# A change to a kernel

A Trainium2 kernel in raw Bass. Each change is traced through the code before it is run; then its result is given, and at the end why.

## The inputs

From the reference program:

~~~python
D_MODEL = 1024
BATCH = 1
SEQ = 512
DEPTH = 1
EPS = 1e-6
N_SUB = 3
D_FF = 2816
CHUNK = 64
HG_HEADS = 4
HG_DK = 128
HG_DV = 128
HG_QK = HG_HEADS * HG_DK
HG_WIDTH = HG_HEADS * HG_DV
GLA_HEADS = 4
GLA_DK = 64
GLA_DV = 128
GLA_K = GLA_HEADS * GLA_DK
GLA_V = GLA_HEADS * GLA_DV
GLA_RANK = 16
GLA_NORMALIZER = 16.0
IN_SPLITS = (HG_QK, HG_QK, HG_WIDTH, HG_WIDTH,
             GLA_K, GLA_K, GLA_V, GLA_V, GLA_RANK,
             D_MODEL, D_MODEL)
IN_WIDTH = sum(IN_SPLITS)
IN_OFFSETS = tuple(int(o) for o in np.cumsum(IN_SPLITS)[:-1])
kernel_name = 'hybrid_hgrn2_gla_macaron_adaln'
_drawn_inputs = setup_inputs
def setup_inputs(seed: int = 0) -> dict:
    key = jax.random.key(seed)
    ks = jax.random.split(key, 20)
    D = D_MODEL
    def w(k, shape, fan_in, s=1.0):
        return jax.random.normal(k, shape, jnp.float32) * (s * fan_in ** -0.5)
    return {
        'x': jax.random.normal(ks[0], (BATCH, SEQ, D), jnp.float32),
        'c': jax.random.normal(ks[1], (BATCH, D), jnp.float32),
        'w_ada': w(ks[2], (DEPTH, D, N_SUB * 3 * D), D, 0.5),
        'b_ada': 0.02 * jax.random.normal(ks[3], (DEPTH, N_SUB * 3 * D), jnp.float32),
        'norm_gains': 1.0 + 0.02 * jax.random.normal(ks[4], (DEPTH, N_SUB, D), jnp.float32),
        'ffn1_w_in': w(ks[5], (DEPTH, D, 2 * D_FF), D),
        'ffn1_w_down': w(ks[6], (DEPTH, D_FF, D), D_FF),
        'w_in_mix': w(ks[7], (DEPTH, D, IN_WIDTH), D),
        'w_gk_up': w(ks[8], (DEPTH, GLA_RANK, GLA_K), GLA_RANK),
        'b_gk_up': 0.1 * jax.random.normal(ks[9], (DEPTH, GLA_K), jnp.float32),
        'lb_logits': 0.5 * jax.random.normal(ks[10], (DEPTH + 1, HG_QK), jnp.float32),
        'hg_norm': 1.0 + 0.02 * jax.random.normal(ks[11], (DEPTH, HG_DV), jnp.float32),
        'gla_norm': 1.0 + 0.02 * jax.random.normal(ks[12], (DEPTH, GLA_DV), jnp.float32),
        'w_up_hg': w(ks[13], (DEPTH, HG_WIDTH, D), HG_WIDTH),
        'w_up_gla': w(ks[14], (DEPTH, GLA_V, D), GLA_V),
        'w_out': w(ks[15], (DEPTH, D, D), D),
        'ffn2_w_in': w(ks[16], (DEPTH, D, 2 * D_FF), D),
        'ffn2_w_down': w(ks[17], (DEPTH, D_FF, D), D_FF),
        'final_norm': 1.0 + 0.02 * jax.random.normal(ks[18], (D,), jnp.float32),
    }
def setup_inputs(seed=0):
    import zlib
    import numpy as np
    out = dict(_drawn_inputs(seed))
    spreads = {}
    factors = {'b_ada': 3.137,
     'norm_gains': 8.0,
     'b_gk_up': 8.0,
     'lb_logits': 8.0,
     'hg_norm': 8.0,
     'gla_norm': 8.0,
     'final_norm': 2.906}
    for name, (base, spread) in spreads.items():
        noise = np.random.default_rng([zlib.crc32(name.encode()), seed]).standard_normal(out[name].shape)
        drawn = base * np.exp(spread * noise) if base else spread * noise
        out[name] = __import__('jax').numpy.asarray(drawn.astype(out[name].dtype))
    for name, factor in factors.items():
        out[name] = (out[name] * factor).astype(out[name].dtype)
    return out
~~~

## The kernel

This version passes the check below. Parts that the changes do not touch are left out, as marked.

~~~python
from contextlib import ExitStack
import concourse.bass as bass
from concourse import mybir
def trunk_program(nc, x, c, w_ada, b_ada, norm_gains, ffn1_w_in, ffn1_w_down, w_in_mix, w_gk_up, b_gk_up,
                  lb_logits, hg_norm, gla_norm, w_up_hg, w_up_gla, w_out, ffn2_w_in, ffn2_w_down,
                  final_norm, out):
    F32, F32R, BF16, I8 = mybir.dt.float32, mybir.dt.float32r, mybir.dt.bfloat16, mybir.dt.int8
    ACT, ALU = mybir.ActivationFunctionType, mybir.AluOpType
    ds = bass.ds
    P = 128
    T = x.shape[1]
    D = x.shape[2]
    DB = D // P
    TT = T // P
    FF = ffn1_w_down.shape[1]
    FB = FF // P
    CW = 256
    NP = FF // CW
# ... lines 19 to 23 left out
    AW = 512
# ... lines 25 to 30 left out
    N_F1IN = 0
    N_F1DOWN = N_F1IN + 2 * NP
    N_MIX = N_F1DOWN + 11
    MIX = [("hf", HF, 0), ("hq", HQ, 0), ("vh", HI, 0), ("gh", HG, 0), ("hf", HF, 1), ("hq", HQ, 1),
# ... lines 35 to 41 left out
    for j, (kind, _, half) in enumerate(MIX):
# ... lines 43 to 45 left out
    with ctx:
        def sb(name, shape, dt=F32):
            return ctx.enter_context(nc.sbuf_tensor(name, shape, dt))
        def sem(name):
            return ctx.enter_context(nc.semaphore(name))
        X = sb("X", [P, DB, T])
# ... lines 52 to 54 left out
        S = sb("S", [P, T])
        PT = sb("PT", [P, 124])
        PST = sb("PST", [124, P])
        MOD = sb("MOD", [P, 9 * DB])
        AV = sb("AV", [P, 4, DB])
# ... lines 60 to 62 left out
        ONES = sb("ONES", [P, P])
# ... lines 64 to 78 left out
        H_BYTES = DB * T * 4
        ARENA = 106496
        arena = sb("arena", [P, (ARENA + 2 * H_BYTES) // 4])
        base = arena_offset(nc, arena)
        def place(name, shape, offset, dt=F32):
            return nc.alloc_sbuf_tensor_at(name, shape, dt, offset=base + offset)
        HO = ARENA
        HH = place("HH", [P, DB, T], HO, F32R)
        HL = place("HL", [P, DB, T], HO + H_BYTES, F32R)
# ... lines 88 to 90 left out
        NT = 2 * FB * T * 4 - 8192
        TN = place("TN", [P, 2, T], NT)
        HFULL = place("HFULL", [P, 2, T], NT + 4096)
# ... lines 94 to 98 left out
        LWH = [place("LWH0", [P, LAST_K[0], CW], HO + 5 * 2048, F32R), place("LWH1", [P, LAST_K[1], CW], HO + 4 * 2048, F32R)]
        LWL = [place("LWL0", [P, LAST_K[0], CW], HO + H_BYTES + 5 * 2048, F32R),
               place("LWL1", [P, LAST_K[1], CW], HO + H_BYTES + 4 * 2048, F32R)]
        ADAW = [place(f"ADAW{s}", [P, 2, AW], 94208 + 4096 * s) for s in range(2)]
        YF = [place(f"YF{s}", [P, T], 94208 + 2048 * s) for s in range(2)]
        ACC = place("ACC", [P, AW], 102400)
        ADA0 = place("ADA0", [P, 2, DB, 2, AW], 0)
# ... lines 106 to 111 stand in the diff
        CHG = place("CHG", [P, HEADS, T], 16384)
        VHG = place("VHG", [P, TT, 512], 24576)
        QGL = place("QGL", [P, 2, T], 32768)
        KGL = place("KGL", [P, 2, T], 36864)
        CGL = place("CGL", [P, 2, T], 40960)
        VGL = place("VGL", [P, TT, 512], 45056)
        GO = place("GO", [P, 2 * HEADS, T], 53248)
        KP = place("KP", [P, 6, T], 69632)
        SC = place("SC", [P, TT * 640], 81920)
        QP = place("QP", [P, 6, T // 2], 92160)
# ... lines 122 to 130 left out
        PS = ctx.enter_context(nc.psum_tensor("PS", [P, 8, 512], F32))
# ... lines 132 to 142 left out
        consts = sem("consts")
        small_t, small_ready = sem("small_t"), sem("small_ready")
        cond_ready, lb_ready = sem("cond_ready"), sem("lb_ready")
# ... lines 146 to 151 stand in the diff
        low_hi, low_lo = sem("low_hi"), sem("low_lo")
        ada_in = [sem(f"ada_in{s}") for s in range(2)]
        ada_acc = sem("ada_acc")
        ada_red = sem("ada_red")
        mod_ready = sem("mod_ready")
        xready = sem("xready")
# ... lines 158 to 161 left out
        av_ready, t_ready = sem("av_ready"), sem("t_ready")
        h_hi, h_lo = sem("h_hi"), sem("h_lo")
        silu_done, umul_done = sem("silu_done"), sem("umul_done")
# ... lines 165 to 172 left out
        exps, prep = sem("exps"), sem("prep")
# ... lines 174 to 186 left out
        LEVELS = [64, 32, 16, 8, 4, 2]
# ... lines 188 to 192 left out
        def blocks(ap, size):
            return ap.rearrange("p (n b) -> p n b", b=size)
# ... lines 195 to 211 left out
                     (115, 116, 118, 119, 121, 125), (122, 123, 124, 126, 128, 131)]
        GK_AT = 80
# ... lines 214 to 225 stand in the diff
            return (2, 3) if j % 2 == 0 else (0, 1)
        small, row = [], 0
# ... lines 228 to 235 left out
        def _(sp):
            def load(n, nslot, dst_cols, src, wait=None):
                if wait is not None:
                    sp.wait_ge(unit_lo, wait)
                sp.dma_start(dst_cols, src).then_inc(raw_in[nslot], 16)
# ... lines 241 to 245 left out
            for t in range(TT):
                sp.dma_start(XST[:, t, :], xv[t * P:(t + 1) * P, :]).then_inc(x_in, 16)
# ... lines 248 to 253 left out
            def load_ada(acc, col):
                for j in range(4):
                    sp.wait_ge(ada_acc, acc + 2 * j - 2)
                    sp.dma_start(ADAW[j % 2][:, :, :], ada_rows[:, 2 * j:2 * j + 2, col]).then_inc(ada_in[j % 2], 16)
# ... lines 258 to 260 left out
            for n, col in ((0, 0), (1, FF)):
                sp.dma_start(raw(n)[:, 0:KH, :], cols(w1, col, 0, KH)).then_inc(low_in[n], 16)
            load_ada0(1)
            for n, col in ((0, 0), (1, FF)):
                sp.dma_start(raw(n)[:, KH:DB, :], cols(w1, col, KH, KH)).then_inc(raw_in[n], 16)
            def load_down(base_n, i, w):
                for q in range(2):
# ... lines 268 to 283 stand in the diff
                    sp.dma_start(LRAW[0][:, :, :], cols(ffn1_w_down[0], 3 * CW, 16, FB - 16)).then_inc(last_in, 16)
            wm = w_in_mix[0]
            for j, (kind, col, half) in enumerate(MIX):
# ... lines 287 to 289 left out
            for pair in range(DB // 2):
# ... lines 291 to 294 left out
                sp.wait_ge(unit_lo, n + 1)
                sp.dma_start(up[:, 0:4, :], cols(w_up_hg[0], CW * pair, 0, 4)).then_inc(raw_in[slot(n)], 16)
                sp.dma_start(up[:, 4:8, :], cols(w_up_gla[0], CW * pair, 0, 4)).then_inc(raw_in[slot(n)], 16)
                if pair == 1:
                    piece = NP + 6
                    sp.wait_ge(y_lo, 2 * HEADS)
# ... lines 301 to 304 left out
            sp.wait_ge(unit_done, N_END + 11)
            sp.dma_start(LRAW[1][:, :, :], cols(w_out[0], 3 * CW)).then_inc(last_in, 16)
# ... lines 307 to 312 left out
            for t in range(TT):
                sp.wait_ge(fin_v if t < 2 else fin_a, t % 2 + 1)
                sp.dma_start(out[0, t * P:(t + 1) * P, :], OUTT[:, t, :]).then_inc(out_dma, 16)
            sp.wait_ge(out_dma, 16 * TT)
        @block.gpsimd
        def _(pool):
# ... lines 319 to 324 left out
            def done(ins):
# ... lines 326 to 376 left out
        def _(pe):
            mm = nc.tensor.matmul
# ... lines 379 to 386 left out
            def unit(n, value, banks, ahi, alo, kb0=0, nk=DB, first=True, last=True, wait_h=None,
                     width=CW, before=None):
                pe.wait_ge(unit_lo, value)
                whi, wlo = weights(n, width)
                for k in range(nk):
                    if before is not None:
                        before(k)
                    if wait_h is not None:
                        pe.wait_ge(h_lo, wait_h + k + 1)
                    for m in range(max(width // P, 1)):
                        w = slice(m * P, min((m + 1) * P, width))
                        rows = w.stop - w.start
                        ins = three(PS[0:rows, banks[m], :], whi[:, k, w], wlo[:, k, w], ahi[:, kb0 + k, :],
                                    alo[:, kb0 + k, :], first and k == 0, last and k == nk - 1)
                ins.then_inc(unit_done, 1)
# ... lines 402 to 438 left out
            def half_sum(g, th):
                ps = PS[:, 7 - th, half_t(th)]
                if th == 0:
# ... lines 442 to 444 left out
                    mm(ps, ONES[:, :], SG[:, 1, half_t(th)], start=False, stop=True).then_inc(ssq_done, 1)
                else:
                    pe.wait_ge(sacc, SACC_LAST[g] + 10)
                    pe.wait_ge(mod_ready, NP + 5 + g)
                    mm(ps, ONES[:, :], S[:, half_t(th)], start=True, stop=True).then_inc(ssq_done, 1)
            def first_units(n0, banks, g):
                for th in range(2):
                    for u in range(2):
                        n = n0 + u
# ... lines 454 to 460 stand in the diff
                                w = slice(m * P, (m + 1) * P)
                                ins = three(PS[:, banks[u][m], half_t(th)], whi[:, k, w], wlo[:, k, w],
                                            HH[:, k, half_t(th)], HL[:, k, half_t(th)], k == 0, k == DB - 1)
                        if th:
                            ins.then_inc(unit_done, 1)
            def sum_squares(g):
                pe.wait_ge(sacc, 9 * g + 9)
                mm(PS[:, 7, :], ONES[:, :], S[:, :], start=True, stop=True).then_inc(ssq_done, 1)
# ... lines 469 to 471 left out
            pe.wait_ge(x_in, 16 * TT)
            def transpose_x(b):
                for t in range(TT):
                    ins = nc.tensor.transpose(PS[:, X0_BANK[b], t * P:(t + 1) * P], XST[:, t, b * P:(b + 1) * P],
# ... lines 476 to 483 stand in the diff
                ins.then_inc(tn_done, 1)
            def ada0_columns(half):
                return [(s, m, DB * s + 4 * half + m) for s in range(2) for m in range(4)]
            def ada0_reduce(half):
                pe.wait_ge(ada_acc, 16 * half + 16)
                for s, m, col in ada0_columns(half):
                    whole = not PE_TERMS[half]
                    ins = mm(PS[:, 6, col:col + 1], ACC0[half][:, AW * s + m * P:AW * s + (m + 1) * P],
                             ONES[:, 0:1], start=whole, stop=whole or (s, m) == (1, 3))
                ins.then_inc(ada_red, 2)
# ... lines 494 to 496 left out
            for k in PE_TERMS[0]:
                pe.wait_ge(ada0_in[k], 16)
                for j, (s, m, col) in enumerate(ada0_columns(0)):
                    mm(PS[:, 6, col:col + 1], ADA0[:, 0, k, s, m * P:(m + 1) * P], COND[:, k:k + 1],
# ... lines 501 to 513 stand in the diff
                for m in range(4):
                    ins = mm(PS[:, 6, m:m + 1], ACC[:, m * P:(m + 1) * P], ONES[:, 0:1], start=True, stop=True)
                ins.then_inc(ada_red, 1)
            def ada_reduce_at(at, acc, mod):
                def go(k):
                    if k == at:
                        ada_reduce(acc, mod)
                return go
            def first_pair():
                for n in range(2):
# ... lines 524 to 536 stand in the diff
                            ada0_reduce(1)
                        pe.wait_ge(h_lo, k + 1)
                        for m in range(2):
                            w = slice(m * P, (m + 1) * P)
                            three(PS[:, 2 * n + m, :], whi[:, k, w], wlo[:, k, w], HH[:, k, :], HL[:, k, :], k == 0, False)
                for n in range(2):
# ... lines 543 to 551 stand in the diff
                            ins = three(PS[:, 2 * n + m, :], whi[:, k, w], wlo[:, k, w], HH[:, k, :], HL[:, k, :], False,
                                        k == DB - 1)
                    ins.then_inc(unit_done, 1)
            def swiglu_in(base_n, which, with_ada, first=0):
                with pe.Fori(first, NP) as i:
                    for half in range(2):
                        n = base_n + half
                        if half == 0:
                            pe.wait_ge(silu_done, 1 + NP * which + i)
# ... lines 561 to 567 stand in the diff
                for piece, (kb0, nk) in enumerate(((0, 8), (8, 8), (16, FB - 16))):
                    if piece == 2:
                        pe.wait_ge(u_lo, 1 + NP * (which + 1))
                        pe.wait_ge(u_hi, NP * (which + 1))
                    if piece == 2 and q == 1:
                        unit_x(n0 + piece, value0 + piece, banks, UH, UL, kb0, nk, first=False)
                    else:
                        unit(n0 + piece, value0 + piece, banks, UH, UL, kb0, nk, first=piece == 0, last=piece == 2)
# ... lines 576 to 582 stand in the diff
            for pair in range(3):
# ... lines 584 to 590 stand in the diff
                pe.wait_ge(unit_lo, n + 1)
                whi, wlo = weights(n)
                for k in range(DB):
                    for m in range(2):
                        w = slice(m * P, (m + 1) * P)
                        for th in range(2):
                            ins = three(PS[:, 2 + 2 * th + m, half_t(th)], whi[:, k, w], wlo[:, k, w],
                                        UH[:, 8 * piece + k, half_t(th)], UL[:, 8 * piece + k, half_t(th)],
                                        piece == 0 and k == 0, False)
                ins.then_inc(unit_done, 1)
                if piece == 0:
                    ada_reduce(DB * (NP + 6), NP + 5)
            last_unit(0, UH, UL, 16, False, (1, 1, 0))
# ... lines 604 to 610 stand in the diff
                    pe.wait_ge(evac_v, a)
                if g == 2:
                    pe.wait_ge(near_done, 6 * a + 2)
                for j in range(2):
                    l = 2 * g + j
                    for t in range(TT):
                        ins = mm(PS[:, bank, 256 * j + 64 * t:256 * j + 64 * t + 64],
                                 KP[r, l, t * P:(t + 1) * P], QP[r, l, 64 * t:64 * t + 64], start=True, stop=True)
                ins.then_inc(score_done, 1)
            def score_diagonal(a):
# ... lines 621 to 623 left out
                for t in range(TT):
                    tok = slice(t * P, (t + 1) * P)
                    ins = mm(PS[:, 5, tok], k[r, tok], q[r, tok], start=True, stop=True)
# ... lines 627 to 633 stand in the diff
                    mm(PS[0:64, 6, 64 * t:64 * t + 64], KL[r, t * P:t * P + 64], QU[r, t * P + 64:(t + 1) * P],
                       start=True, stop=True)
                for j in range(2):
                    ins = mm(PS[:, 6, 256 + P * j:256 + P * (j + 1)], W256[r, 2 * j * P:(2 * j + 1) * P],
# ... lines 638 to 655 left out
            def head_norm(a):
                pe.wait_ge(sq_o, a + 1)
                pe.wait_ge(og_done, a + 1)
                mm(PS[:, 7, :], ONES[:, :], norm_in(a)[0], start=True, stop=True).then_inc(n_done, 1)
# ... lines 660 to 698 left out
            for pair in range(DB // 2):
                n = N_END + 3 * pair
                for b in range(2):
                    if pair == 0:
                        pe.wait_ge(mix_evac, len(MIX) - 1 + b)
                        unit(n + b, n + b + 1, (2 * b, 2 * b + 1), HH, HL,
                             before=lambda k: stages_at(8 * (len(MIX) + b) + k))
# ... lines 706 to 762 left out
        def _(act):
            A = nc.scalar.activation
            chain = [0]
            def self_wait(ins):
                chain[0] += 1
                ins.then_inc(act_self, 1)
                act.wait_ge(act_self, chain[0])
# ... lines 770 to 772 left out
            def split_hi(n, raw_val, done_val=None, size=UNIT):
# ... lines 774 to 776 left out
                A(WH[slot(n)][:, 0:size], RAW[slot(n)][:, 0:size], ACT.Copy).then_inc(unit_hi, 1)
            def down_size(piece):
                return (UNIT, UNIT, (FB - 16) * CW)[piece]
            def square(b, x_val, sq_free, ap=None):
                act.wait_ge(xready, x_val)
                act.wait_ge(sacc, sq_free)
                A(SG[:, b % 2, :], ap, ACT.Square).then_inc(sq_ready, 1)
            def rms(g):
                act.wait_ge(ssq_done, g + 1)
                A(RMS[:, :], PS[:, 7, :], ACT.Ln, bias=EPST[:, 0:1], scale=1.0 / D).then_inc(x_ln, 1)
                act.wait_ge(x_ln, g + 1)
                A(RMS[:, :], RMS[:, :], ACT.Exp, scale=-0.5).then_inc(x_rms, 1)
            def half_rms(g, th):
                done = 2 * g + th
                act.wait_ge(ssq_done, done)
                A(RMS[:, half_t(th)], PS[:, 7 - th, half_t(th)], ACT.Ln, bias=EPST[:, 0:1], scale=1.0 / D).then_inc(x_ln, 1)
                act.wait_ge(x_ln, done)
                A(RMS[:, half_t(th)], RMS[:, half_t(th)], ACT.Exp, scale=-0.5).then_inc(x_rms, 1)
            def half_square(b, th, x_val):
                act.wait_ge(xready, x_val)
                A(SG[:, b % 2, half_t(th)], X[:, b, half_t(th)], ACT.Square).then_inc(sq_ready, 1)
            def half_block(g, th, b):
                if th == 0 and b == (5 if g == 1 else 4):
                    act.wait_ge(last_done, g)
                j = DB * th + b
                act.wait_ge(t_ready, DB + 2 * DB * (g - 1) + j + 1)
                A(HH[:, b, half_t(th)], TNH[:, j % 4, :], ACT.Identity, bias=MOD[:, 3 * DB * g + b:3 * DB * g + b + 1])\
                    .then_inc(h_hi, 1)
            def next_hi(n, part):
# ... lines 806 to 810 left out
                A(WH[slot(n)][:, cut], RAW[slot(n)][:, cut], ACT.Copy).then_inc(unit_hi if part else next_half, 1)
            def last_blocks(g, x0, sacc0, n):
# ... lines 813 to 824 left out
                half_rms(g, 0)
                half_square(6, 1, x0 + 9)
# ... lines 827 to 837 stand in the diff
                act.wait_ge(last_in, 16 * (e + 1))
                A(LWH[e][:, :, :], LRAW[e][:, :, :], ACT.Copy).then_inc(last_hi, 1)
            def norm_blocks(g):
                act.wait_ge(av_ready, g + 1)
                for b in range(DB):
                    act.wait_ge(t_ready, DB * g + b + 1)
                    if b >= 2:
                        act.wait_ge(h_lo, DB * g + b - 1)
                    a, sh = AV[:, g, b:b + 1], MOD[:, 3 * DB * g + b:3 * DB * g + b + 1]
                    if b:
                        A(HFULL[:, b % 2, :], TN[:, b % 2, :], ACT.Identity, bias=sh, scale=a)
                    A(HH[:, b, :], TN[:, b % 2, :], ACT.Identity, bias=sh, scale=a).then_inc(h_hi, 1)
# ... lines 850 to 860 left out
            act.wait_ge(x_in, 16 * TT)
# ... lines 862 to 866 left out
            A(R4[:, :], SS[:, :], ACT.Ln, bias=EPST[:, 0:1], scale=1.0 / D).then_inc(first_ln, 1)
# ... lines 868 to 870 left out
            for t in range(TT):
                A(DIAG[:, t, :], IDENT[:, :], ACT.Copy, scale=R4[:, t:t + 1]).then_inc(dg_ready, 1)
            def park(b):
                act.wait_ge(tn_done, b + 1)
                A(TN0[:, b, :], PS[:, TN0_BANK[b], :], ACT.Copy).then_inc(tn_copied, 1)
            def copy_x(b, done):
                act.wait_ge(xt_done, done)
# ... lines 878 to 915 stand in the diff
                    n = base_n
                    act.wait_ge(unit_done, 2 * i + n + 1)
                    act.wait_ge(u_lo, 1 + NP * which + i)
                    A(SG[:, :, :], PS[:, 0:2, :], ACT.Silu).then_inc(silu_done, 1)
                    split_hi(n + 2, 16 * i + raw_value(n + 2), 2 * i + n + 1)
                    split_hi(n + 3, 16 * i + raw_value(n + 3), 2 * i + n + 2)
                    act.wait_ge(umul_done, 1 + NP * which + i + 1)
                    A(UH[:, ds(2 * i, 2), :], SG[:, :, :], ACT.Copy).then_inc(u_hi, 1)
# ... lines 924 to 927 left out
            def down(base_n, i, x0, sacc0, last=False, final=False, qs=(0, 1)):
                for q in qs:
# ... lines 930 to 934 left out
                    for m in range(2):
# ... lines 936 to 941 left out
                        if final:
# ... lines 943 to 945 left out
                            A(YF[g % 2][:, :], blk, ACT.Copy, scale=PT[:, PC_FINAL + g:PC_FINAL + g + 1]).then_inc(fin_y, 1)
# ... lines 947 to 1100 left out
        def _(dve):
            V = nc.vector
            chain = [0]
            def self_wait(ins):
                chain[0] += 1
                ins.then_inc(dve_self, 1)
                dve.wait_ge(dve_self, chain[0])
# ... lines 1108 to 1155 left out
            def next_lo(n, part):
# ... lines 1157 to 1163 left out
                ins = V.tensor_tensor(WL[slot(n)][:, cut], RAW[slot(n)][:, cut], WH[slot(n)][:, cut].bitcast(F32), ALU.subtract)
# ... lines 1165 to 1198 left out
            def scale_vector(g):
                V.scalar_tensor_tensor(AV[:, g, :], MOD[:, 3 * DB * g + DB:3 * DB * g + 2 * DB], 1.0,
                                       PT[:, PC_GAIN + DB * g:PC_GAIN + DB * (g + 1)], ALU.add, ALU.mult).then_inc(av_ready, 1)
# ... lines 1202 to 1204 left out
            V.tensor_tensor(LBD[:, :], PT[:, PC_LB:PC_LB + HEADS], PT[:, PC_LB + HEADS:PC_LB + 2 * HEADS],
                            ALU.subtract).then_inc(lb_ready, 1)
            dve.wait_ge(cond_ready, 1)
            def ada_term(k, acc_tile, w, acc_val):
                if k == 0:
                    V.tensor_scalar(acc_tile, w, COND[:, 0:1], None, ALU.mult).then_inc(ada_acc, 1)
                else:
                    dve.wait_ge(ada_acc, acc_val)
                    V.scalar_tensor_tensor(acc_tile, w, COND[:, k:k + 1], acc_tile, ALU.mult, ALU.add).then_inc(ada_acc, 1)
            def ada0_term(half, k):
                dve.wait_ge(ada0_in[DB * half + k], 16)
                w = ADA0[:, half, k, :, :].rearrange("p s c -> p (s c)")
                skipped = len(PE_TERMS[half])
                before = 16 * half + 2 * skipped + 2 * sum(1 for j in range(k) if j not in PE_TERMS[half])
                if k == 0:
                    V.tensor_scalar(ACC0[half][:, :], w, COND[:, 0:1], None, ALU.mult).then_inc(ada_acc, 2 + 2 * skipped)
                else:
                    dve.wait_ge(ada_acc, before)
                    V.scalar_tensor_tensor(ACC0[half][:, :], w, COND[:, k:k + 1], ACC0[half][:, :], ALU.mult, ALU.add)\
                        .then_inc(ada_acc, 2)
            def vectors0(half):
                def part(ap):
                    return ap.rearrange("p (s b) -> p s b", b=DB)[:, :, 4 * half:4 * half + 4]
                dve.wait_ge(ada_red, 2 * half + 2)
                V.tensor_tensor(part(MOD[:, 0:2 * DB]), part(PS[:, 6, 0:2 * DB]), part(PT[:, PC_BADA:PC_BADA + 2 * DB]),
                                ALU.add).then_inc(mod_ready, 2)
                dve.wait_ge(mod_ready, 2 * half + 2)
                V.scalar_tensor_tensor(AV[:, 0, 4 * half:4 * half + 4], MOD[:, DB + 4 * half:DB + 4 * half + 4], 1.0,
# ... lines 1233 to 1244 stand in the diff
                V.tensor_tensor(WL[n][:, 0:half_unit], RAW[n][:, 0:half_unit], WH[n][:, 0:half_unit].bitcast(F32),
                                ALU.subtract).then_inc(low_lo, 1)
            def high_split(n):
                dve.wait_ge(unit_hi, n + 1)
                V.tensor_tensor(WL[n][:, half_unit:UNIT], RAW[n][:, half_unit:UNIT],
                                WH[n][:, half_unit:UNIT].bitcast(F32), ALU.subtract).then_inc(unit_lo, 1)
# ... lines 1251 to 1272 stand in the diff
                dve.wait_ge(ada_red, red_val)
                for k in range(DB):
                    j = k // 2
                    if k % 2 == 0:
                        dve.wait_ge(ada_in[j % 2], in_val + 16 * (j // 2 + 1))
                    ada_term(k, ACC[:, :], ADAW[j % 2][:, k % 2, :], acc0 + k)
            def add_ada_bias(i, piece):
                dve.wait_ge(ada_red, i + piece + 1)
                V.tensor_tensor(MOD[:, ds(4 * i + 4 * piece, 4)], PS[:, 6, 0:4], PT[:, ds(4 * i + PC_BADA + 4 * piece, 4)],
                                ALU.add).then_inc(mod_ready, 1)
            def swiglu_step(base_n, which, i, bias, piece):
# ... lines 1284 to 1292 stand in the diff
                split_lo(n + 3, 2 * i + n + 4, 2 * i + n + 2)
# ... lines 1294 to 1303 stand in the diff
                else:
                    xb = X[:, ds(4 * i + b, 1), :].rearrange("p a t -> p (a t)")
                    gg = GATE[:, gate, ds(4 * i + b, 1)]
                V.scalar_tensor_tensor(xb, PS[:, bank, :], gg, xb, ALU.mult, ALU.add).then_inc(xready, 1)
            def down(base_n, i, gate, sq0, sacc0, half0, last=False, ada=False, qs=(0, 1)):
                for q in qs:
                    for piece in range(3):
# ... lines 1311 to 1320 left out
                        if not (last and q == 1 and piece >= 1):
                            nxt = (piece + 2) % 3
                            size = (FB - 16) * CW if nxt == 2 and not (q == 1 and piece > 0) else UNIT
# ... lines 1324 to 1331 stand in the diff
            clear_s()
            scale_vector(1)
# ... lines 1334 to 1341 left out
            dve.wait_ge(mod_ready, NP + 6)
            self_wait(V.tensor_copy(GATE[:, 1, :], MOD[:, 5 * DB:6 * DB]))
            def decays(p):
# ... lines 1345 to 1351 left out
                V.tensor_tensor_scan(cc, RST[:, :], cc, 0.0, ALU.mult, ALU.add).then_inc(cum, 1)
# ... lines 1353 to 1356 left out
                V.tensor_tensor(blocks(KL[:, :], CHUNK), tot.to_broadcast([P, NC, CHUNK]), blocks(cc, CHUNK),
                                ALU.subtract).then_inc(kl_diff, 1)
                t1 = cc.rearrange("p (n b) -> p n b", b=CHUNK)[:, :, CHUNK - 1]
                if p:
                    dve.wait_ge(exps, 10 * p - 7)
# ... lines 1362 to 1364 left out
                self_wait(V.tensor_tensor(GT[:, 1, 1:7:5], t1[:, 2:6:3], t1[:, 3:5], ALU.add))
                V.tensor_tensor(GT[:, 1, 0:8:7], GT[:, 1, 1:7:5], t1[:, 1:7:5], ALU.add).then_inc(gtab, 1)
            def decayed(p):
                q, k = PREPS[p]["q"], PREPS[p]["k"]
                dve.wait_ge(mix_evac, PREP_NEEDS[p])
# ... lines 1370 to 1375 stand in the diff
                    for j in range(2):
                        cs = slice(4 * j + c0, 4 * j + c0 + 2)
                        ins = V.tensor_tensor(blocks(W256[:, :], CHUNK)[:, cs, :], blocks(src[:, :], CHUNK)[:, cs, :],
                                              FT[:, 0, cs].unsqueeze(2).to_broadcast([P, 2, CHUNK]), ALU.mult)
                    ins.then_inc(prep, 1)
                for src, c0 in ((KL, 0), (QU, 4)):
# ... lines 1382 to 1395 stand in the diff
                    dve.wait_ge(score_done, 6 * a + g + 1)
                    for j in range(2):
                        l = 2 * g + j
                        h = LEVELS[l] // 2
                        near = diag.rearrange("p i (n b) -> p i n b", b=2 * h)[:, :, :, h:2 * h]
                        ps = PS[:, 4 + g % 2, 256 * j:256 * (j + 1)].rearrange("p (i n h) -> p i n h", i=TT, h=h)
# ... lines 1402 to 1409 left out
            def gate_out(a):
                dve.wait_ge(sq_o, a + 1)
                dve.wait_ge(mix_evac, G_NEEDS[a])
                V.tensor_tensor(GO[:, a, :], GO[:, a, :], PS[:, 7, :], ALU.mult).then_inc(og_done, 1)
            def finish(a):
# ... lines 1415 to 1417 left out
                V.scalar_tensor_tensor(GO[:, a, :], GO[:, a, :], gain, norm_in(a)[1], ALU.mult, ALU.mult).then_inc(yf_ready, 1)
            def output_lo(a):
                dve.wait_ge(y_hi, a + 1)
                V.tensor_tensor(YL[a // HEADS][:, a % HEADS, :], GO[:, a, :], YH[a // HEADS][:, a % HEADS, :].bitcast(F32),
                                ALU.subtract).then_inc(y_lo, 1)
            def decay_gla(g):
                cc = CGL[:, g, :]
                dve.wait_ge(gk_abs, g + 1)
                V.tensor_scalar(cc, PS[:, 6 + g, :], PT[:, PC_BGK + g:PC_BGK + g + 1], 0.0, ALU.add, ALU.min).then_inc(gk_sub, 1)
                dve.wait_ge(gk_sub, 2 * g + 1)
                dve.wait_ge(gk_ln, g + 1)
                V.tensor_tensor(cc, cc, S[:, :], ALU.subtract).then_inc(gk_sub, 1)
                dve.wait_ge(gk_sub, 2 * g + 2)
                self_wait(V.tensor_scalar(cc, cc, 1.0 / 16.0, None, ALU.mult))
            for step in ORDER:
# ... lines 1433 to 1441 left out
                elif kind == "V":
                    if j == 0:
                        dve.wait_ge(consts, 9 + 4 * len(LEVELS))
# ... lines 1445 to 1529 left out
~~~

## The check

Each version is built for the chip and then run in the instruction-level simulator with its race detector on. The run must end, and the outputs must be finite and agree with the reference within bounds. A version can fail by a data race, a semaphore race, a deadlock, NaN or inf, wrong values, a read of memory that it has not written, or a refusal by the build. The simulator fills memory that was never written with NaN and refuses most reads of bytes that still belong to an earlier tile.

## Change 1, to the kernel above

~~~diff
--- before.py
+++ after.py
@@ -106,6 +106,7 @@
         XST = place("XST", [P, TT, D], 65536)
         ACC0 = [place("ACC0a", [P, 2 * AW], NT), place("ACC0b", [P, 2 * AW], 2 * FB * T * 4)]
         TN0 = place("TN0", [P, DB, T], HO + H_BYTES)
+        RMS0 = place("RMS0", [P, T], HO + H_BYTES + (DB - 1) * T * 4)
         DIAG = place("DIAG", [P, TT, P], 104448)
         QHG = place("QHG", [P, HEADS, T], 0)
         KHG = place("KHG", [P, HEADS, T], 8192)
@@ -146,6 +147,7 @@
         xt_done = sem("xt_done")
         ss_done, dg_ready = sem("ss_done"), sem("dg_ready")
         first_ln, first_r = sem("first_ln"), sem("first_r")
+        spread_done, spread_copied, first_t = sem("spread_done"), sem("spread_copied"), sem("first_t")
         tn_done, tn_copied = sem("tn_done"), sem("tn_copied")
         av_half = sem("av_half")
         low_in = [sem("low_in0"), sem("low_in1")]
@@ -214,12 +216,11 @@
         ORDER = ("E0 E1 a0 b0 E2 V0 A0 E3 a1 Q0 b1 T0 E4 U0 V1 A1 Q1 E5 T1 a2 U1 b2 E6 V2 A2 E7 Q2 a3 T2 b3 U2 E8 "
                  "V3 G0 G1 A3 E9 Q3 a4 T3 E10 b4 U3 V4 A4 E11 E12 Q4 V5 A5 a5 T4 b5 U4 Q5 E13 V6 T5 A6 U5 E14 Q6 "
                  "V7 T6 A7 U6 S0 Q7 T7 U7").split()
-        X0_BANK = (0, 1, 2, 2, 5, 7, 4, 5)
+        X0_BANK = (0, 1, 2, 4, 5, 7, 4, 5)
         HT = T // 2
         SACC_LAST = (None, 9, 19)
         PE_TERMS = ((1,), ())
-        TN0_BANK = (4, 5, 7, 3, 4, 5, 7, 4)
-        TN0_AFTER = {4: 1, 5: 2, 6: 3, 7: 5}
+        TN0_BANK = (4, 5, 7, 2)
         def half_t(th):
             return slice(th * HT, (th + 1) * HT)
         def mix_banks(j):
@@ -268,16 +269,19 @@
                     for piece, (kb0, nk) in enumerate(((0, 8), (8, 8), (16, FB - 16))):
                         n = base_n + 3 * q + piece
                         load(n, slot(n), raw(n, nk), cols(w, ds(2 * CW * i + q * CW, CW), kb0, nk), 6 * i + n - 1)
-            with sp.Fori(0, NP - 1) as i:
+            def load_pair(i):
                 load(2, 0, raw(2), cols(w1, ds(CW * i + CW, CW)), 2 * i + 1)
                 load(3, 1, raw(3), cols(w1, ds(CW * i + CW + FF, CW)), 2 * i + 2)
-                load_ada(4 * DB + DB * i, ds(AW * i + 4 * AW, AW))
+            load_pair(0)
+            with sp.Fori(1, NP - 1) as i:
+                load_pair(i)
+                load_ada(3 * DB + DB * i, ds(AW * i + 3 * AW, AW))
             for j in range(11):
                 n = N_F1DOWN + j
                 kb0, nk = ((0, 8), (8, 8), (16, FB - 16))[j % 3]
                 load(n, slot(n), raw(n, nk), cols(ffn1_w_down[0], j // 3 * CW, kb0, nk), n - 1)
-                if j in (2, 5, 8):
-                    piece = NP + 3 + j // 3
+                if j in (1, 2, 5, 8):
+                    piece = NP + 2 + (1, 2, 5, 8).index(j)
                     load_ada(DB * piece, slice(piece * AW, (piece + 1) * AW))
                 if j == 6:
                     sp.wait_ge(unit_done, 2 * NP)
@@ -454,7 +458,7 @@
                         pe.wait_ge(unit_lo, n + 1)
                         whi, wlo = weights(n)
                         for k in range(DB):
-                            if th == 0 and u == 0 and k == 5:
+                            if th == 0 and u == 0 and k == 4:
                                 half_sum(g, 1)
                             pe.wait_ge(h_lo, DB + 2 * DB * (g - 1) + DB * th + k + 1)
                             for m in range(2):
@@ -476,8 +480,6 @@
                                               IDENT[:, :])
                 ins.then_inc(xt_done, 1)
             def normalised(b):
-                if b in TN0_AFTER:
-                    pe.wait_ge(tn_copied, TN0_AFTER[b])
                 for t in range(TT):
                     ins = mm(PS[:, TN0_BANK[b], t * P:(t + 1) * P], XST[:, t, b * P:(b + 1) * P], DIAG[:, t, :],
                              start=True, stop=True)
@@ -501,13 +503,15 @@
                        start=k == PE_TERMS[0][0] and j == 0, stop=False)
             pe.wait_ge(small_ready, 1)
             pe.wait_ge(dg_ready, TT)
-            for b in range(4):
+            for b in (0, 1):
                 normalised(b)
+            ada0_reduce(0)
             pe.wait_ge(xready, 3)
-            transpose_x(3)
-            ada0_reduce(0)
-            for b in (4, 5):
+            for b in (2, 3):
                 normalised(b)
+            for t in range(TT):
+                ins = mm(PS[:, 3, t * P:(t + 1) * P], ONES[:, :], DIAG[:, t, :], start=True, stop=True)
+            ins.then_inc(spread_done, 1)
             def ada_reduce(acc, mod):
                 pe.wait_ge(ada_acc, acc)
                 pe.wait_ge(mod_ready, mod)
@@ -524,13 +528,18 @@
                     pe.wait_ge(low_lo, n + 1)
                     whi, wlo = weights(n)
                     for k in range(DB // 2):
+                        if n == 0 and k == 2:
+                            for b, parked in ((3, 1), (4, 2)):
+                                pe.wait_ge(tn_copied, parked)
+                                transpose_x(b)
                         if n == 0 and k == 3:
-                            normalised(6)
-                        if n == 1 and k == 1:
-                            normalised(7)
+                            pe.wait_ge(tn_copied, 3)
+                            transpose_x(5)
+                        if n == 1 and k == 0:
+                            pe.wait_ge(spread_copied, 1)
                         if n == 1 and k == 2:
-                            for b in (4, 5, 6):
-                                pe.wait_ge(tn_copied, b + 2)
+                            for b in (6, 7):
+                                pe.wait_ge(xready, b - 2)
                                 transpose_x(b)
                         if n == 1 and k == 3:
                             pe.wait_ge(mod_ready, 2)
@@ -543,9 +552,6 @@
                     pe.wait_ge(unit_lo, n + 1)
                     whi, wlo = weights(n)
                     for k in range(DB // 2, DB):
-                        if n == 0 and k == 5:
-                            pe.wait_ge(xready, 5)
-                            transpose_x(7)
                         pe.wait_ge(h_lo, k + 1)
                         for m in range(2):
                             w = slice(m * P, (m + 1) * P)
@@ -561,7 +567,7 @@
                         else:
                             pe.wait_ge(umul_done, 1 + NP * which + i)
                         unit(n, 2 * i + n + 1, (2 * half, 2 * half + 1), HH, HL, wait_h=0 if half == 0 and first == 0 else None,
-                             before=ada_reduce_at(5, 4 * DB + DB * i, 3 + i) if with_ada and half == 0 else None)
+                             before=ada_reduce_at(5, 3 * DB + DB * i, 2 + i) if with_ada and half == 0 else None)
             def down_pair(n0, q, value0, x_value, which, after_first=None):
                 banks = (2 * q, 2 * q + 1)
                 pe.wait_ge(xready, x_value)
@@ -576,7 +582,11 @@
                     if piece == 0 and after_first is not None:
                         after_first()
             first_pair()
-            swiglu_in(N_F1IN, 0, True, first=1)
+            for half in range(2):
+                n = N_F1IN + half
+                pe.wait_ge(silu_done if half == 0 else umul_done, 2)
+                unit(n, n + 3, (2 * half, 2 * half + 1), HH, HL)
+            swiglu_in(N_F1IN, 0, True, first=2)
             pe.wait_ge(u_lo, NP)
             pe.wait_ge(u_hi, NP - 1)
             pe.wait_ge(silu_done, 1 + NP)
@@ -584,7 +594,7 @@
                 n = N_F1DOWN + 3 * pair
                 i, q = divmod(pair, 2)
                 down_pair(n, q, n + 1, 8 + 2 * pair - 2, 0,
-                          (lambda: ada_reduce(DB * (NP + 3 + pair), NP + 2 + pair)) if pair else None)
+                          lambda: ada_reduce(DB * (NP + 3 + pair), NP + 2 + pair))
             pe.wait_ge(xready, 8 + 2 * 3 - 2)
             for piece in range(2):
                 n = N_F1DOWN + 9 + piece
@@ -604,7 +614,7 @@
             def score_levels(a, g):
                 p, r = prep_of(a), rows_of(a)
                 bank = 4 + g % 2
-                pe.wait_ge(prep, 18 * p + 6 + 4 * (g + 1))
+                pe.wait_ge(prep, 18 * p + 2 + 4 * (g + 1))
                 if g == 0 and a:
                     pe.wait_ge(evac_a, 2 * a)
                 if g == 1 and a:
@@ -627,7 +637,7 @@
                 ins.then_inc(score_done, 1)
             def score_far(a):
                 p, r = prep_of(a), rows_of(a)
-                pe.wait_ge(prep, 18 * p + 6)
+                pe.wait_ge(prep, 18 * p + 18)
                 if a:
                     pe.wait_ge(evac_a, 2 * a - 1)
                 for t in range(TT):
@@ -827,11 +837,9 @@
                 half_block(g, 0, 0)
                 half_block(g, 0, 1)
                 half_square(7, 1, x0 + 10)
-                for b in range(2, 6):
+                for b in range(2, DB):
                     half_block(g, 0, b)
                 half_rms(g, 1)
-                for b in range(6, DB):
-                    half_block(g, 0, b)
                 for b in range(DB):
                     half_block(g, 1, b)
             def last_split_hi(e):
@@ -878,38 +886,41 @@
                 A(X[:, b, :], PS[:, X0_BANK[b], :], ACT.Copy).then_inc(xready, 1)
             for b in range(3):
                 copy_x(b, b + 1)
-            for b in range(4):
+            for b in range(2):
                 park(b)
-            copy_x(3, 4)
             half_unit = UNIT // 2
             def low_half(n):
                 act.wait_ge(low_in[n], 16)
                 A(WH[n][:, 0:half_unit], RAW[n][:, 0:half_unit], ACT.Copy).then_inc(low_hi, 1)
             def first_block(b):
-                if b >= 2:
+                if 2 <= b < 4:
                     act.wait_ge(h_lo, b - 1)
                 a, sh = AV[:, 0, b:b + 1], MOD[:, b:b + 1]
-                if b % 4:
+                if b >= 4:
+                    act.wait_ge(first_t, b - 3)
+                    A(HH[:, b, :], HFULL[:, b % 2, :], ACT.Identity, bias=sh).then_inc(h_hi, 1)
+                    return
+                if b:
                     A(HFULL[:, b % 2, :], TN0[:, b, :], ACT.Identity, bias=sh, scale=a)
                 A(HH[:, b, :], TN0[:, b, :], ACT.Identity, bias=sh, scale=a).then_inc(h_hi, 1)
             low_half(0)
             act.wait_ge(av_half, 1)
             first_block(0)
             first_block(1)
+            park(2)
+            first_block(2)
+            park(3)
+            first_block(3)
+            act.wait_ge(spread_done, 1)
+            A(RMS0[:, :], PS[:, 3, :], ACT.Copy).then_inc(spread_copied, 1)
             low_half(1)
-            first_block(2)
-            first_block(3)
-            for b in range(4, DB):
-                park(b)
-            for b in range(4, 7):
+            for b in range(3, DB):
                 copy_x(b, b + 1)
             for n in range(2):
                 act.wait_ge(raw_in[n], 16)
                 A(WH[n][:, half_unit:UNIT], RAW[n][:, half_unit:UNIT], ACT.Copy).then_inc(unit_hi, 1)
-            act.wait_ge(av_ready, 1)
             for b in range(4, DB):
                 first_block(b)
-            copy_x(7, 8)
             silu_tables()
             def swiglu_in(base_n, which):
                 with act.Fori(0, NP) as i:
@@ -1233,12 +1244,21 @@
                                        PT[:, PC_GAIN + 4 * half:PC_GAIN + 4 * half + 4], ALU.add, ALU.mult)\
                     .then_inc(av_ready if half else av_half, 1)
             def first_lo(b):
-                if b % 4 == 0:
-                    dve.wait_ge(av_ready if b else av_half, 1)
-                    self_wait(V.tensor_scalar(HFULL[:, 0, :], TN0[:, b, :], AV[:, 0, b:b + 1], MOD[:, b:b + 1],
-                                              ALU.mult, ALU.add))
+                if b == 0:
+                    dve.wait_ge(av_half, 1)
+                    self_wait(V.tensor_scalar(HFULL[:, 0, :], TN0[:, 0, :], AV[:, 0, 0:1], MOD[:, 0:1], ALU.mult, ALU.add))
                 dve.wait_ge(h_hi, b + 1)
-                V.tensor_tensor(HL[:, b, :], HFULL[:, b % 2, :], HH[:, b, :].bitcast(F32), ALU.subtract).then_inc(h_lo, 1)
+                if b < 4:
+                    V.tensor_tensor(HL[:, b, :], HFULL[:, b % 2, :], HH[:, b, :].bitcast(F32), ALU.subtract).then_inc(h_lo, 1)
+                else:
+                    V.scalar_tensor_tensor(HL[:, b, :], HFULL[:, b % 2, :], MOD[:, b:b + 1], HH[:, b, :].bitcast(F32),
+                                           ALU.add, ALU.subtract).then_inc(h_lo, 1)
+            def first_norm(b):
+                dve.wait_ge(xready, b + 1)
+                if b >= 6:
+                    dve.wait_ge(h_lo, b - 1)
+                V.scalar_tensor_tensor(HFULL[:, b % 2, :], X[:, b, :], AV[:, 0, b:b + 1], RMS0[:, :], ALU.mult, ALU.mult)\
+                    .then_inc(first_t, 1)
             half_unit = UNIT // 2
             def low_split(n):
                 dve.wait_ge(low_hi, n + 1)
@@ -1251,22 +1271,31 @@
             for k in range(DB):
                 if k not in PE_TERMS[0]:
                     ada0_term(0, k)
+            vectors0(0)
             low_split(0)
-            vectors0(0)
             dve.wait_ge(tn_copied, 1)
             first_lo(0)
+            ada0_term(1, 0)
             first_lo(1)
+            ada0_term(1, 1)
+            first_lo(2)
+            ada0_term(1, 2)
+            first_lo(3)
             low_split(1)
-            first_lo(2)
-            ada0_term(1, 0)
-            first_lo(3)
-            for k in range(1, DB):
+            for k in range(3, DB):
                 ada0_term(1, k)
             high_split(0)
             vectors0(1)
+            dve.wait_ge(av_ready, 1)
+            dve.wait_ge(spread_copied, 1)
+            dve.wait_ge(h_lo, 4)
+            first_norm(4)
+            first_norm(5)
             first_lo(4)
+            first_norm(6)
             first_lo(5)
             high_split(1)
+            first_norm(7)
             first_lo(6)
             first_lo(7)
             def ada_piece(red_val, in_val, acc0):
@@ -1284,9 +1313,9 @@
                 n = base_n
                 split_lo(n + 2, 2 * i + n + 3, 2 * i + n + 1)
                 if bias:
-                    add_ada_bias(i, 3)
+                    add_ada_bias(i, 2)
                 if piece:
-                    ada_piece(i + 4, 32 * i, DB * i + 4 * DB)
+                    ada_piece(i + 3, 32 * i - 32, DB * i + 3 * DB)
                 dve.wait_ge(silu_done, 1 + NP * which + i + 1)
                 dve.wait_ge(unit_done, 2 * i + n + 2)
                 V.tensor_tensor(SG[:, :, :], SG[:, :, :], PS[:, 2:4, :], ALU.mult).then_inc(umul_done, 1)
@@ -1294,10 +1323,10 @@
                 dve.wait_ge(u_hi, NP * which + i + 1)
                 V.tensor_tensor(UL[:, ds(2 * i, 2), :], SG[:, :, :], UH[:, ds(2 * i, 2), :].bitcast(F32),
                                 ALU.subtract).then_inc(u_lo, 1)
-            swiglu_step(N_F1IN, 0, 0, False, True)
-            with dve.Fori(1, NP - 1) as i:
+            swiglu_step(N_F1IN, 0, 0, False, False)
+            swiglu_step(N_F1IN, 0, 1, False, True)
+            with dve.Fori(2, NP) as i:
                 swiglu_step(N_F1IN, 0, i, True, True)
-            swiglu_step(N_F1IN, 0, NP - 1, True, False)
             def add_to_x(i, b, bank, gate, x_val=None):
                 if isinstance(i, int):
                     xb, gg = X[:, 4 * i + b, :], GATE[:, gate, 4 * i + b:4 * i + b + 1]
@@ -1324,8 +1353,7 @@
                             split_lo(n + 2, 6 * i + n + 3, 6 * i + n + 1, size)
                         if ada and piece == 0:
                             done = NP + 3 + 2 * i + q
-                            if 2 * i + q:
-                                add_ada_bias(0, done - 1)
+                            add_ada_bias(0, done - 1)
                             ada_piece(done, 32 * (done - 4), DB * done)
             dve.wait_ge(mod_ready, 6)
             self_wait(V.tensor_scalar(GATE[:, 0, :], MOD[:, 2 * DB:3 * DB], 0.5, None, ALU.mult))
@@ -1370,6 +1398,14 @@
                 dve.wait_ge(exps, 10 * p + 2)
                 V.tensor_tensor(QU[:, :], QU[:, :], q, ALU.mult).then_inc(prep, 1)
                 V.tensor_tensor(KL[:, :], KL[:, :], k, ALU.mult).then_inc(prep, 1)
+                for l, B in enumerate(LEVELS):
+                    h = B // 2
+                    dve.wait_ge(exps, 10 * p + 4)
+                    qp = QP[:, l, :].rearrange("p (n h) -> p n h", h=h)
+                    V.tensor_tensor(qp, qp, blocks(q, B)[:, :, h:B], ALU.mult).then_inc(prep, 1)
+                    dve.wait_ge(exps, 10 * p + 5 + l)
+                    kp = blocks(KP[:, l, :], B)[:, :, 0:h]
+                    V.tensor_tensor(kp, kp, blocks(k, B)[:, :, 0:h], ALU.mult).then_inc(prep, 1)
                 dve.wait_ge(exps, 10 * p + 3)
                 dve.wait_ge(prep, 18 * p + 2)
                 for src, c0 in ((KL, 0), (QU, 2)):
@@ -1382,14 +1418,6 @@
                     cs = slice(c0, c0 + 4)
                     V.tensor_tensor(blocks(W512[:, :], CHUNK)[:, cs, :], blocks(src[:, :], CHUNK)[:, cs, :],
                                     FT[:, 1, cs].unsqueeze(2).to_broadcast([P, 4, CHUNK]), ALU.mult).then_inc(prep, 1)
-                for l, B in enumerate(LEVELS):
-                    h = B // 2
-                    dve.wait_ge(exps, 10 * p + 4)
-                    qp = QP[:, l, :].rearrange("p (n h) -> p n h", h=h)
-                    V.tensor_tensor(qp, qp, blocks(q, B)[:, :, h:B], ALU.mult).then_inc(prep, 1)
-                    dve.wait_ge(exps, 10 * p + 5 + l)
-                    kp = blocks(KP[:, l, :], B)[:, :, 0:h]
-                    V.tensor_tensor(kp, kp, blocks(k, B)[:, :, 0:h], ALU.mult).then_inc(prep, 1)
             diag = SC[:, :].rearrange("p (i x) -> p i x", x=5 * P)[:, :, 0:P]
             def copy_near(a):
                 for g in range(3):
~~~

### Trace

1. The hunks, in order.
- RMS0 [P,T] is placed over TN0/HL block 7; semaphores spread_done, spread_copied and first_t are added.
- X0_BANK becomes (0,1,2,4,5,7,4,5); TN0_BANK shrinks to (4,5,7,2); TN0_AFTER goes.
- SP: ada pieces load one pair later, and piece 13 loads at j=1 of the down loop.
- PE: half_sum(g,1) moves from k=5 to k=4. The start is rebuilt with normalised(0..3), a ones-by-DIAG spread into bank 3, and moved transposes. Pair 1 is peeled, and ada reduces shift by one.
- PE/DVE: W256/W512 move after the level products; the waits on prep change.
- ACT: half_rms(g,1) follows all th=0 blocks. Start blocks 4..7 come from HFULL.
- DVE: first_norm is added, first_lo changes, and ada steps shift.

2. Spread value. `mm(PS[:, 3, ...], ONES[:, :], DIAG[:, t, :]` sums each DIAG column over partitions. DIAG is `IDENT` scaled by R4, so each row of bank 3 holds R4 of token t*128+j on every partition. The four matmuls fill 512 columns of one bank. Operands are SBUF and output is PSUM. `dg_ready, TT` covers DIAG. ONES was already an operand of ada0_reduce(0), ahead on this queue; its wait on consts is left out. The value is right.

3. Does RMS0 collide with HL? RMS0 is HO+H_BYTES+7*2048, which is HL[7]. TN0[7] is no longer written by a park. DVE writes HL[7] in first_lo(7), after `h_hi` 8; ACT reaches that only after first_t 4, which first_norm(7) gives on completing its RMS0 read. DVE waits spread_copied before first_norm(4). The bytes are written first and replaced last.

4. Banks at the start.
- Banks 0,1,2 hold x blocks 0..2. normalised(0),(1) use 4,5. After `xready, 3`, normalised(2) uses 7 and normalised(3) bank 2.
- transpose_x(3) into 4 waits tn_copied 1, (4) into 5 waits 2, (5) into 7 waits 3: each matches the parked block.
- transpose_x(6) into 4 waits xready 4 (block 3 copied), and (7) into 5 waits xready 5 (block 4 copied).
- Unit n=1 writes banks 2 and 3. `spread_copied, 1` is raised by ACT after park(3) and as it finishes bank 3. ACT is FIFO, so bank 2 is free as well.
- Unit n=0 writes banks 0,1, already covered by xready 3.
No conflict remains.

5. Can the start hang?
- ACT: copies 0..2, park 0,1, low_half(0), av_half. av_half needs ada_red 2, which needs ada_acc 16: DVE gives 4 plus six times 2 = 16. The normalised blocks that PE runs before ada0_reduce(0) need only banks 4,5.
- ACT park(2), park(3) need PE past xready 3, satisfied. first_block(2) needs h_lo 1, first_block(3) h_lo 2; DVE gives both.
- DVE low_split(1) needs low_half(1) on ACT, which waits spread_done; PE issues that before first_pair.
- ACT copy_x(6) needs PE at n=1,k=2, which needs low_lo 2, issued by then. PE n=1,k=3 needs ada_acc 32; DVE's remaining half-1 terms precede high_split(0), so it does not yet wait on ACT's unit_hi.
- vectors0(1) then gets ada_red 4. first_norm needs xready up to 8; ACT's copies all precede its first_block(4).
The chain ends.

6. HFULL reuse. first_norm(4),(5) follow `h_lo, 4`, so lows 2 and 3 have been read out. first_norm(6) waits h_lo 5; first_lo(4) had waited h_hi 5, so ACT's read of slot 0 is also done. first_norm(7) waits h_lo 6 likewise. ACT no longer writes HFULL for b≥4, so dropping its h_lo wait costs nothing. ACT's removed av_ready wait is replaced by first_t, given after DVE waited av_ready, which follows mod_ready 4. The values agree: HFULL = x*AV*r, HH = HFULL+shift, HL = HFULL+shift−HH. The Vector operands are all SBUF on the same partitions, with [P,1] scalars.

7. Ada counts, NP=11. Pieces 0..3 give ada_acc 32, ada_red 4, mod_ready 4.
- SP loop i=1: acc 32, column 4*AW (piece 4). i=9: piece 12. j=1,2,5,8 give 13,14,15,16. Piece 17 keeps its own reduce.
- DVE step 1: ada_piece(4, 0, 32). Step 2: bias 2+2=4 needs ada_red 5; then piece 5 with red 5, in 32. Step 10: bias 12, then ada_piece(13, 288, 104); nine earlier pieces at 32 make 288.
- PE i=2: acc 40, mod 4. i=10: acc 104, mod 12. Down pair 0: acc 112, mod 13. Down DVE done=14: bias 13, red 14, in 320.
All agree.

8. Does DVE step 10 wait for an ada load SP cannot reach? Piece 13 is loaded after down loads j=0 and j=1, which wait unit_lo 21 and 22. Step 9 splits units 20 and 21, reaching 22. load_ada(13) first needs ada_acc 102; piece 12, done in step 9, gives 104. The wait is met. In down, DVE's new bias wait needs PE's reduce after unit 22, whose unit_lo 23 comes from step 10's first split. It closes.

9. Peeled pair 1: `unit(n, n + 3, ...)` gives 2*1+n+1. The waits at 2 equal 1+i for i=1. No reduce is due there because piece 4 is reduced at i=2.

10. prep order per p: two products, twelve level products, then four increments from the W products, 18 in all. score_levels g needs 2+4(g+1): 6, 10, 14, each covering two levels. score_far at 18p+18 covers all W. The kept `prep, 18 * p + 2` is met early by DVE's first two increments. Could ACT overwrite FT or QU for p+1 while the later W products read them? ACT's waits there are left out. The printed gtab, cum and kl_diff increments for p+1 come on the same Vector queue, and if ORDER's a/b steps are decays/decayed, after b of p.

11. half_rms(g,1) later: ACT first needs t_ready through block 7 of th=0. DVE's order there is left out, but first-half t values precede second-half ones by the t_ready count. PE at k=4 waits only sacc and mod_ready, whose squares ACT issued before block 2. No printed line closes a cycle. Bank 6 remains guarded by mod_ready.

12. No fault follows. The riskiest access is RMS0 over HL[7], closed by `act.wait_ge(first_t, b - 3)` before h_hi 8. Residual risk sits in unprinted waits on prep and tn_copied. The forecast is a pass.

Verdict before the run: it passes the check (chance of passing: 82 in 100).

### Result

The version failed with a data race.

~~~text
RaceCondition: Single-core race (core 0)
READ(TN0_74) without proper synchronization with prior op WRITE(TN0_74) which is Activation instruction #24, but this READ is only synchronized with Activation instructions through #20.
Prior Instruction I-5106 : ACT Activation wait:S[tn_done]>=1 out=[dt.float32@TN0_74_set:[[4096, 128], [1, 512]]] in=[dt.float32@PS_set+2048:[[4096, 128], [1, 512]], 0, 1, 0] func=ActivationFunctionType.Copy  update:S[tn_copied]++1
Current Instruction I-5112 : ACT Activation wait:S[av_half]>=1 out=[dt.float32r@HH_49_set:[[4096, 128], [1, 512]]] in=[dt.float32@TN0_74_set:[[4096, 128], [1, 512]], dt.float32@MOD_set:[[72, 128], [1, 1]], dt.float32@AV_set:[[32, 128], [1, 1]], 0] func=ActivationFunctionType.Identity  update:S[h_hi]++1
~~~

## Trying a fix

The message names two ACT instructions: I-5106, Activation #24, is `park(0)`, which writes TN0 and raises `tn_copied`. I-5112 is the HH write of `first_block(0)`, which reads TN0 after `av_half` and is ordered only behind ACT through #20. Queue order does not make #24's write visible. Before the change, DVE ran `low_split(0)`, which waits `low_hi`, ahead of `vectors0(0)`, so `av_half` implied every park. The moved `vectors0(0)` cuts that chain. Block 1 has the same gap. `park(2)` and `park(3)` now directly precede their blocks, and `h_lo` 1 and 2 cover neither. Each block below 4 needs its own `tn_copied` count, b + 1. Waiting in `first_block` serves all four; restoring the DVE order would leave blocks 2 and 3 racing.

~~~diff
--- before.py
+++ after.py
@@ -894,4 +894,6 @@
                 A(WH[n][:, 0:half_unit], RAW[n][:, 0:half_unit], ACT.Copy).then_inc(low_hi, 1)
             def first_block(b):
+                if b < 4:
+                    act.wait_ge(tn_copied, b + 1)
                 if 2 <= b < 4:
                     act.wait_ge(h_lo, b - 1)
~~~

Each read of TN0 on ACT now follows completion of the park that wrote it, for blocks 0 to 3. The parks precede those waits on ACT, and PE supplies `tn_done` without needing any block, so no cycle arises. A later park's increment follows the counted ones, as DVE's existing wait for `tn_copied` 1 already requires. No count or placement changes. The remaining risk is a hidden fault in the reordered `prep` products or the later `half_rms`, whose partners are left out. Chance of passing: 77 in 100.

The patched version passed the check.

The run confirms that nothing further fails once `act.wait_ge(tn_copied, b + 1)` stands before blocks 0 to 3; the patched version was not run on a chip. It cures the fault, because each read now waits for its own park to complete. The try's sentence that `av_half` implied every park before the change is too wide: it implied the parks of blocks 0 to 3. The parks of blocks 4 to 7 came later on ACT, and `av_ready` covered them through the `unit_hi` wait in `high_split(0)`. That restoring the DVE order would not do is reasoned from the printed lines, not tested.

## Why change 1 failed

The rule, taken from the message, is that issue order on ACT does not order a read after a write: the reader must be synchronised through the writer's completion. Before the change, the `low_hi` wait in DVE's `low_split(0)` supplied that for blocks 0 to 3, because all four parks preceded `low_half(0)` on ACT.

Harm on a chip is unclear: the Trainium skill ("VectorE: DVE Perf Modes") measures stale same-engine reads mostly on VectorE, and says one intervening op removed them there. For block 0, `park(1)` and `low_half(0)` intervene; `park(2)` and `first_block(2)` are adjacent.

The trace in hindsight. Step 5 went wrong. It listed "ACT: copies 0..2, park 0,1, low_half(0), av_half" and tested only whether the chain ends. No step asked which wait orders `park(b)`'s write before `first_block` reads it, although `first_block` prints no `tn_copied` wait.

The diff shows `vectors0(0)` moving above `low_split(0)`; step 1 reduced this to "ada steps shift". Following `av_half` back to its last ACT wait would have shown the loss.

Step 12 named RMS0 over HL[7] as riskiest and laid residual risk on "unprinted waits on prep and tn_copied"; the park and the reader that lacked a wait between them both stood in printed code. Its conclusion "No fault follows" was false. The counts in steps 7 and 8 recompute correctly.

To carry over. When a change reorders two steps on one engine, list which earlier writes the first step's wait had covered for later readers. Check a writer and a later reader of the same bytes on ACT's or DVE's queue for a completion wait or an explicit drain as strictly as across engines.
